# A change to a kernel

A Trainium2 kernel in raw Bass. Each change is traced through the code before it is run; then its result is given, and at the end why.

## The inputs

From the reference program:

~~~python
D_MODEL = 1024
BATCH = 1
SEQ = 256
DEPTH = 1
CHUNK = 64
NORM_EPS = 1e-5
SB_HEADS = 8
SB_HEAD_DIM = 64
SB_WIDTH = SB_HEADS * SB_HEAD_DIM
Q_BLOCK = 128
POOL_WINDOWS = (2, 4, 8, 16)
POOL_GROUPS = len(POOL_WINDOWS)
POOL_GROUP_DIM = 128
POOL_WIDTH = POOL_GROUPS * POOL_GROUP_DIM
MIX_WIDTH = SB_WIDTH + POOL_WIDTH
IN_PROJ_WIDTH = 3 * SB_WIDTH + POOL_WIDTH
N_EXPERTS = 32
TOP_K = 4
D_FF = D_MODEL
SWIGLU_LIMIT = 7.0
SWIGLU_ALPHA = 1.702
EXPERT_BLOCK = 256
kernel_name = "stickbreak_pool_hybrid_moe"
_drawn_inputs = setup_inputs
def setup_inputs(seed: int = 0) -> dict:
    key = jax.random.key(seed)
    ks = jax.random.split(key, 17)
    f32 = jnp.float32
    nrm = lambda k, shape, s: jax.random.normal(k, shape, f32) * s
    L = DEPTH
    return {
        "x": jax.random.normal(ks[0], (BATCH, SEQ, D_MODEL), f32),
        "norm1_g": 1.0 + nrm(ks[1], (L, D_MODEL), 0.02),
        "w_in": nrm(ks[2], (L, D_MODEL, IN_PROJ_WIDTH), D_MODEL ** -0.5),
        "sb_norm_g": 1.0 + nrm(ks[3], (L, SB_WIDTH), 0.02),
        "w_pool": nrm(ks[4], (L, POOL_GROUPS, POOL_GROUP_DIM, POOL_GROUP_DIM), POOL_GROUP_DIM ** -0.5),
        "pool_scale": 1.0 + nrm(ks[5], (L, POOL_GROUPS, POOL_GROUP_DIM), 0.02),
        "w_out": nrm(ks[6], (L, MIX_WIDTH, D_MODEL), MIX_WIDTH ** -0.5),
        "norm2_g": 1.0 + nrm(ks[7], (L, D_MODEL), 0.02),
        "w_router": nrm(ks[8], (L, D_MODEL, N_EXPERTS), D_MODEL ** -0.5),
        "b_router": nrm(ks[9], (L, N_EXPERTS), 0.01),
        "w_gate_up": nrm(ks[10], (L, N_EXPERTS, D_MODEL, 2 * D_FF), D_MODEL ** -0.5),
        "b_gate_up": nrm(ks[11], (L, N_EXPERTS, 2 * D_FF), 0.02),
        "w_down": nrm(ks[12], (L, N_EXPERTS, D_FF, D_MODEL), D_FF ** -0.5),
        "b_down": nrm(ks[13], (L, N_EXPERTS, D_MODEL), 0.02),
        "final_norm_g": 1.0 + nrm(ks[14], (D_MODEL,), 0.02),
    }
def setup_inputs(seed=0):
    import zlib
    import numpy as np
    out = dict(_drawn_inputs(seed))
    spreads = {}
    factors = {'b_router': 2.869, 'b_gate_up': 6.653, 'b_down': 7.547, 'final_norm_g': 2.869}
    for name, (base, spread) in spreads.items():
        noise = np.random.default_rng([zlib.crc32(name.encode()), seed]).standard_normal(out[name].shape)
        drawn = base * np.exp(spread * noise) if base else spread * noise
        out[name] = __import__('jax').numpy.asarray(drawn.astype(out[name].dtype))
    for name, factor in factors.items():
        out[name] = (out[name] * factor).astype(out[name].dtype)
    return out
~~~

## The kernel

This version passes the check below. Parts that the changes do not touch are left out, as marked.

~~~python
from contextlib import ExitStack
import concourse.bass as bass
from concourse import mybir
F32 = mybir.dt.float32
I32 = mybir.dt.int32
BF16 = mybir.dt.bfloat16
ALU = mybir.AluOpType
ACT = mybir.ActivationFunctionType
AX_X = mybir.AxisListType.X
P = 128
EPS = 1e-5
TOP_K = 4
# ... lines 13 to 15 left out
SLOTS = 64
SENTINEL = 2.0e38
TAKEN = 3.0e38
def build(nc, x, norm1_g, w_in, sb_norm_g, w_pool, pool_scale, w_out, norm2_g, w_router, b_router,
          w_gate_up, b_gate_up, w_down, b_down, final_norm_g, out):
    _, S, D = x.shape
# ... lines 22 to 25 left out
    _, NG, GC, _ = w_pool.shape
    HD = 64
    TT = S // P
    KD = D // P
# ... lines 30 to 32 left out
    assert (S, D, F, NIN, NE, SBW, NG, GC) == (256, 1024, 1024, 2048, 32, 512, 4, 128)
    CHUNK = 2048
    RING = 16
    UP_CHUNKS = KD
    DOWN_CHUNKS = KF // 2
    PER_EXPERT = UP_CHUNKS + DOWN_CHUNKS
    BODY = 4
    PAIRS = 5
    FIRST = 2 + 2 * PAIRS
    NLOOP = (NE - FIRST) // BODY
    PER_PAIR, PER_BODY = 2 * PER_EXPERT, BODY * PER_EXPERT
    EXTRA = 6
    PLACES = RING + EXTRA
    FRONT, LATE = [12, 13, 14, 15, 0, 1], [RING + 4, RING + 5]
    BACK = [*range(2, 8), *range(RING, RING + 4), *range(8, 12)]
    ONCE, SIXTH, ONCE_PLACE = 7, 6, PLACES
    FIRST_PLACES = FRONT + [RING + 5, ONCE_PLACE] + BACK + LATE
    SHARED, LAST = 5, 11
    PAIR_PLACES = (FRONT + BACK + LATE)[0::2] + [(FRONT + BACK)[2 * SHARED]]
    ROUND_OF = (0, 1, 2, 3, 8, 9, 4, LAST)
    ROUND = [PAIR_PLACES[p] for p in ROUND_OF]
    QUAD = 4
    assert len(FIRST_PLACES) == PER_PAIR and sorted(ROUND) == list(range(0, RING, 2))
    assert PER_BODY % RING == 0 and UP_CHUNKS == 8 and DOWN_CHUNKS == 4 and (NE - FIRST) % BODY == 0
# ... lines 57 to 63 stand in the diff
    SINGLE_LOAD = 0
    FIRST_PAIR = [(r, c) for r in range(2) for c in range(UP_CHUNKS)]
    FIRST_PAIR += [(r, UP_CHUNKS + c) for r in range(2) for c in range(DOWN_CHUNKS)]
    def first_signals(pair, chunks=PER_PAIR):
        return sum(FIRST_PLACES[n] // 2 == pair for n in range(chunks)
                   if n not in (SIXTH, ONCE) and (n in SINGLE or n % 2 == 0))
    def pair_sem(p):
        return PAIR_PLACES[p & ~1 if p % 6 < UP_CHUNKS // 2 else p] // 2
    def pair_signal(p):
# ... lines 73 to 90 stand in the diff
        slot = slot_of(m)
        c = m % PER_EXPERT
        if c < UP_CHUNKS:
            return slot // QUAD * 2 if c % QUAD == 0 else None
        return slot // 2
    def ring_signals(pair):
# ... lines 97 to 103 stand in the diff
        "wgu": w_gate_up.rearrange("l e d f -> (l e d) f"),
        "wd": w_down.rearrange("l e f d -> (l e f) d"),
        "bgu": b_gate_up.rearrange("l e (r c) -> (l e) r c", c=HALF),
    }
    with ExitStack() as ctx:
# ... lines 109 to 112 left out
        ring = sb("ring", [P, RING * CHUNK])
        w_qk = ring[:, 0:4 * CHUNK].rearrange("p (k n) -> p k n", k=KD)
        w_v = ring[:, 4 * CHUNK:6 * CHUNK].rearrange("p (k n) -> p k n", k=KD)
        w_u = ring[:, 6 * CHUNK:8 * CHUNK].rearrange("p (k n) -> p k n", k=KD)
        w_o = ring[:, 8 * CHUNK:12 * CHUNK].rearrange("p (k n) -> p k n", k=KD)
# ... lines 118 to 126 left out
        scat_one = [late[:, 3584 + S * r:3584 + S * (r + 1)] for r in range(2)]
        area = sb("area", [P, 10240])
        def part(lo, n, a=None):
            v = area[:, lo:lo + n]
            return v if a is None else v.rearrange("p (a b) -> p a b", a=a)
        hT = part(0, KD * S, KD)
        mixT = [xn[:, 1, S * j:S * (j + 1)] for j in range(4)] + [part(S * j, S) for j in range(4)]
        qkT = part(2048, 2048, 8)
        vtok = part(4096, TT * SBW, TT)
        uT = part(5120, NG * (S + 16), NG)
        lw = [part(6208 + 768 * i, 768, 2) for i in range(2)]
        aw = [part(7744 + 768 * i, 768, 2) for i in range(2)]
        win = [part(9280 + 272 * i, 272) for i in range(2)]
        sq = part(9824, S)
        h2T = part(0, KD * S, KD)
        xT = part(0, 1024, KD)
# ... lines 143 to 149 stand in the diff
            c = HALF * (r ^ half)
            return wide[half * SLOTS:(half + 1) * SLOTS, c:c + HALF]
# ... lines 152 to 162 left out
        roots = bias[:, 0:S]
        spread = [bias[:, S + tt * P:S + (tt + 1) * P] for tt in range(TT)]
        row_of, sel = sb("row_of", [P, 2]), sb("sel", [P, P])
        vecs = sb("vecs", [16, P])
        vecT = sb("vecT", [P, 24])
        ident = sb("ident", [P, P])
        masks = sb("masks", [P, 4 * P])
        negtri, negones, before, headmean = [masks[:, P * i:P * (i + 1)] for i in range(4)]
# ... lines 171 to 178 left out
        gateT, bdown, fg = xT[:, 0:2, :], wrouter[:].rearrange("p k e -> p (k e)"), vecs[0:8, :]
        many = [part(0, 4 * S, 4), masks[:].rearrange("p (a b) -> p a b", a=2),
                small.rearrange("p (a b) -> p a b", a=2)]
        iota = sb("iota", [P, S])
# ... lines 183 to 190 left out
        bank = [acc[:, b // 2, (b % 2) * HALF:(b % 2 + 1) * HALF] for b in range(4)]
        bank += [ctx.enter_context(nc.psum_tensor(f"bank{i}", [P, HALF], F32)) for i in range(4, 8)]
        G1, SBG, PSC = vecT[:, 0:8], vecT[:, 8:12], vecT[:, 12:16]
        G2 = vecT[:, 16:24]
        def d_step(src, k):
            return src[:, k * P:(k + 1) * P]
        def by_steps(cols):
            return cols.rearrange("p (q s) -> p s q", s=QUAD)
# ... lines 199 to 203 left out
        vecs_in = [sem(f"vecs_in{i}") for i in range(4)]
# ... lines 205 to 209 left out
        chunk_in = [sem(f"chunk_in{i}") for i in range(PLACES // 2)]
        pickr_ok, diag_ok, lg_s = map(sem, ("pickr_ok", "diag_ok", "lg_s"))
        bias_in = sem("bias_in")
        chunks_used = sem("chunks_used")
# ... lines 214 to 217 left out
        vec_t, vec_c, g1_c = sem("vec_t"), sem("vec_c"), sem("g1_c")
        warm = sem("warm")
        ssq, rtd, rinv, spread_ok, roots_ok, roots_c = map(
            sem, ("ssq", "rtd", "rinv", "spread_ok", "roots_ok", "roots_c"))
# ... lines 222 to 283 left out
        def _(sp):
# ... lines 285 to 289 left out
            for w, col, done in ((w_v, 2 * SBW, wv_in), (w_u, 3 * SBW, wu_in)):
                for c in range(2):
                    sp.dma_start(w[:, 4 * c:4 * c + 4, :],
                                 w_in[0, c * HALF:(c + 1) * HALF, col:col + SBW].rearrange(
                                     "(k p) n -> p k n", p=P)).then_inc(done, 16)
# ... lines 295 to 299 left out
            def load_two(e, c, s, done=None):
                src = rows_of(e, c, 2)
                dst = pair_place(s).rearrange("p (s f) -> p s f", s=src.shape[1])
                sp.dma_start(dst, src).then_inc(chunk_in[s // 2 if done is None else done], 16)
            def load_one(e, c, s, done=None):
                src = rows_of(e, c, 1)
                dst = place(s).rearrange("p (s f) -> p s f", s=src.shape[1])
                sp.dma_start(dst, src).then_inc(chunk_in[s // 2] if done is None else done, 16)
# ... lines 308 to 310 left out
            def free_first(n):
                s = slot_of(n, "first")
                if 0 <= s < 4:
                    sp.wait_ge(qk_ok, 1)
                elif s == 4:
                    sp.wait_ge(v_ok, 1)
                elif s == 6:
                    sp.wait_ge(u_ok, 2)
                elif s == RING:
# ... lines 320 to 322 left out
                elif s == RING + 2:
                    sp.wait_ge(ms_ok, NPAIR)
                elif s in (8, 10):
                    sp.wait_ge(wo_half, 1 + (s - 8) // 2)
                elif s == 11:
                    sp.wait_ge(wo_ok, 4)
                elif s == RING + 4:
# ... lines 330 to 337 stand in the diff
                    free_first(n)
                    load_two(*chunk(n), slot_of(n, "first"))
                load_once(0)
                for n in (20, 21, 22):
                    free_first(n)
                    load_one(*chunk(n), slot_of(n, "first"))
                sp.wait_ge(lg_ok, 2)
                load_once(1)
                for h in range(2):
                    sp.wait_ge(chunks_used, h + 1)
                    load_one(2, h, PAIR_PLACES[0] + h)
                for p in range(1, LAST):
                    sp.wait_ge(chunks_used, 1 + max(n for n in range(PER_PAIR)
                                                    if FIRST_PLACES[n] // 2 == PAIR_PLACES[p] // 2))
                    load_pair(2, p)
# ... lines 353 to 380 stand in the diff
                load_pair(e, LAST)
                for j in (4, 5):
                    sp.wait_ge(chunks_used, e * PER_EXPERT + 2 * ROUND_OF[j] + 2)
# ... lines 384 to 399 stand in the diff
            with sp.Fori(0, NLOOP - 2) as i:
                for r in range(BODY):
# ... lines 402 to 415 stand in the diff
                else:
                    for n in range(2):
                        sp.wait_ge(chunks_used, base + m + n + 1 - RING)
                        src = rows_of(NE - 1, c + n, 1)
                        dst = place(slot_of(m) + n).rearrange("p (s f) -> p s f", s=src.shape[1])
                        sp.dma_start(dst, src).then_inc(
                            last_in[(m - LAST_SINGLE) // 2] if n else chunk_in[slot_of(m) // 2], 16)
# ... lines 423 to 428 left out
        def _(pool):
            g = nc.gpsimd
            g.memset(ident[:], 0.0).then_inc(pool_c, 1)
# ... lines 432 to 434 left out
            g.affine_select(ident[:], ident[:], compare_op=ALU.not_equal, fill=1.0, base=0,
                            pattern=[[-1, P]], channel_multiplier=1).then_inc(consts, 1)
            g.affine_select(negtri[:], negtri[:], compare_op=ALU.is_ge, fill=0.0, base=0,
                            pattern=[[-1, P]], channel_multiplier=1).then_inc(consts, 1)
            g.affine_select(before[:], before[:], compare_op=ALU.is_gt, fill=0.0, base=0,
                            pattern=[[1, P]], channel_multiplier=-1).then_inc(consts, 1)
            g.iota(iota[:], pattern=[[1, S]], base=0, channel_multiplier=0,
                   allow_small_or_imprecise_dtypes=True).then_inc(iota_f, 1)
            g.iota(row_of[:], pattern=[[-32, 2]], base=0, channel_multiplier=1,
                   allow_small_or_imprecise_dtypes=True).then_inc(row_c, 1)
            for tt in range(TT):
                g.iota(gtab[:, tt, :, 2], pattern=[[0, NE // 2 + 1]], base=tt * P,
# ... lines 447 to 453 left out
            for gr in range(NG):
                pool.wait_ge(u_c, gr // 2 + 1)
                src = uT[:, gr, :]
                for lev in range(gr + 1):
# ... lines 458 to 463 left out
                    g.tensor_tensor(dst[:, 16:16 + S], src[:, 16:16 + S], src[:, 16 - w:16 - w + S],
# ... lines 465 to 468 left out
        def _(act):
            a = nc.scalar
            for i, (src, lo, n) in enumerate(((norm1_g, 0, 8), (sb_norm_g, 8, 4),
# ... lines 472 to 478 stand in the diff
            for tt in range(TT):
                act.wait_ge(tr, 2 * tt + 2)
                for k in range(4):
                    a.activation(hT[:, 4 + k, tt * P:(tt + 1) * P],
                                 bank[5 + 2 * tt][:, k * P:(k + 1) * P], ACT.Copy,
                                 scale=G1[:, 4 + k:5 + k]).then_inc(tr_a, 1)
# ... lines 485 to 490 left out
            act.dma_start(wpool[:], w_pool[0].rearrange("g c d -> c g d")).then_inc(wpool_in, 16)
            act.dma_start(wrouter[:].rearrange("p (c s) e -> p c s e", s=4), w_router[0].rearrange(
# ... lines 493 to 498 stand in the diff
                    cols = slice(hf * HALF, (hf + 1) * HALF)
                    a.activation(step_cols(tt, hf * HALF, HALF), by_steps(xn[:, tt, cols]), ACT.Copy).then_inc(ssq, 1)
# ... lines 501 to 520 left out
            def square_out(j):
                act.wait_ge(o_c, j + 1)
                if j >= 1:
# ... lines 524 to 529 stand in the diff
                                 ACT.Copy, scale=PSC[:, g:g + 1]).then_inc(poolT_ok, 1)
            def head_root(j):
                act.wait_ge(ms_ok, j + 1)
                lo = 0 if j >= 2 else S
                a.activation(head_rms(j), bank[4 + j % 2][:, lo:lo + S], ACT.Sqrt,
# ... lines 535 to 602 left out
            def rows_out(used, r):
                act.wait_ge(chunks_used, used)
                lo = (r % 2) * SLOTS
                a.activation(ypair[lo:lo + SLOTS, 0:HALF], BY[0:SLOTS, :], ACT.Copy).then_inc(y_lo, 1)
            def fast_expert(e, r, gains=False):
                fast_sigmoid(e)
                if gains:
                    last_gains()
                fast_hidden(e)
                rows_out((e + 1) * PER_EXPERT, r)
            with act.If(crowded):
# ... lines 614 to 627 left out
                act.wait_ge(chunk_in[(RING + 4) // 2], 16)
# ... lines 629 to 636 left out
            with act.Else():
# ... lines 638 to 655 left out
                act.wait_ge(chunks_used, NE * PER_EXPERT - DOWN_CHUNKS)
                a.activation(ylast(0, 0), BY[0:SLOTS, :], ACT.Copy).then_inc(y30, 1)
                act.wait_ge(chunks_used, NE * PER_EXPERT)
# ... lines 659 to 674 left out
        def _(dve):
# ... lines 676 to 700 left out
            dve.wait_ge(row_c, 1)
            v.tensor_scalar(row_of[64:P, :], row_of[64:P, :], -64.0, None, ALU.add).then_inc(row_c, 1)
# ... lines 703 to 709 stand in the diff
                v.tensor_tensor(
                    hT[:, k:k + n, tt * P:(tt + 1) * P],
                    bank[4 + 2 * tt][:, k * P:(k + n) * P].rearrange("p (k t) -> p k t", k=n),
                    G1[:, k:k + n].unsqueeze(2).to_broadcast([P, n, P]), ALU.mult).then_inc(g1_c, 1)
# ... lines 714 to 716 left out
            for tt in range(TT):
                dve.wait_ge(rtd, tt + 1)
                v.reciprocal(stat[:, 2 + tt:3 + tt], stat[:, 2 + tt:3 + tt]).then_inc(rinv, 1)
                dve.wait_ge(rinv, tt + 1)
# ... lines 721 to 727 stand in the diff
            roots2 = roots.unsqueeze(1).to_broadcast([P, 2, S])
            dve.wait_ge(qk_ok, 1)
            for b in range(2):
                v.scalar_tensor_tensor(out=qkT[:, 2 * b:2 * b + 2, :],
# ... lines 732 to 738 left out
            def frames_out(b):
                dve.wait_ge(u_ok, b + 1)
                v.tensor_tensor(uT[:, 2 * b:2 * b + 2, 16:16 + S],
# ... lines 742 to 763 left out
            def heads_out(j):
                dve.wait_ge(o_ok, j + 1)
                v.tensor_copy(mixT[j], bank[4 + j % 2][:, 0:S]).then_inc(o_c, 1)
            def pool_mix(g):
# ... lines 768 to 770 left out
                dve.wait_ge(win_out, g + 1)
                v.scalar_tensor_tensor(out=uT[:, g, 16:16 + S], in0=w[:, 16:16 + S],
# ... lines 773 to 778 stand in the diff
            dve.wait_ge(consts, 5)
            v.tensor_copy(before_b[:], before[:]).then_inc(wrouter_c, 1)
            v.reduce_sum(stack[:], ident[:].rearrange("p (a e) -> p e a", a=4), AX_X).then_inc(
# ... lines 782 to 896 left out
            def gathered(q, kh, ready, done, src=BM):
                dve.wait_ge(ready, q + 1)
                v.tensor_tensor(xT[:, 4 * kh:4 * kh + 4, :],
                                src[:].rearrange("p (k t) -> p k t", k=4),
                                G2[:, 4 * kh:4 * kh + 4].unsqueeze(2).to_broadcast([P, 4, P]),
                                ALU.mult).then_inc(done, 1)
# ... lines 903 to 914 left out
            def gathered_first(k, n, src, ready, nth, done):
                dve.wait_ge(ready, nth)
                lo = k % 4 * P
                v.tensor_tensor(xT[:, k:k + n, :],
                                src[:, lo:lo + n * P].rearrange("p (k t) -> p k t", k=n),
                                G2[:, k:k + n].unsqueeze(2).to_broadcast([P, n, P]),
                                ALU.mult).then_inc(done, 1)
# ... lines 922 to 940 left out
            def gate_rows():
                dve.wait_ge(gT_ok, 1)
                v.tensor_copy(gateT, bank[3][:, 0:S].rearrange("p (a b) -> p a b", a=TT)).then_inc(gT_c, 1)
# ... lines 944 to 965 left out
            def rows_out(e, r, used=None):
                dve.wait_ge(chunks_used, (e + 1) * PER_EXPERT if used is None else used)
# ... lines 968 to 1001 left out
            def last_pair():
# ... lines 1003 to 1007 left out
                dve.wait_ge(chunks_used, used + DOWN_CHUNKS)
                v.tensor_copy(ylast(0, 1), BY[SLOTS:P, :]).then_inc(y30, 1)
                dve.wait_ge(chunks_used, used + 2 * DOWN_CHUNKS)
                v.tensor_copy(ylast(1, 1), BM[SLOTS:P, :]).then_inc(y31, 1)
            def first_pair():
# ... lines 1013 to 1019 left out
                dve.wait_ge(chunks_used, UP_CHUNKS + 2)
# ... lines 1021 to 1044 left out
            with dve.If(crowded):
# ... lines 1046 to 1080 left out
                for tt in range(TT):
                    v.tensor_copy(acc[:, tt, :].rearrange("p (c q s) -> p c s q", c=2, s=QUAD),
                                  xres[:, tt, :].rearrange("p (c s q) -> p c s q", c=2, s=QUAD)).then_inc(
                        sum_ok, 1)
            with dve.Else():
# ... lines 1086 to 1090 left out
                with dve.Fori(0, NE // 2 - 3) as i:
# ... lines 1092 to 1108 left out
        def _(pe):
# ... lines 1110 to 1114 left out
                    mm(bank[3][:], ones[:], ones[:].unsqueeze(1).to_broadcast([P, 4, P]), start=True)
            pe.wait_ge(ones_c, 1)
# ... lines 1117 to 1130 stand in the diff
                        m = t.transpose(bank[4 + 2 * tt + kh][:, k * P:(k + 1) * P],
                                        d_step(src[:, tt, :], 4 * kh + k), ident[:])
                    m.then_inc(tr, 1)
            def spread_roots():
                pe.wait_ge(spread_ok, 2)
# ... lines 1136 to 1153 stand in the diff
                    m = mm(bank[c // 2][:, (c % 2) * S:(c % 2 + 1) * S],
                           w_qk[:, k, c * P:(c + 1) * P], hT[:, k, :],
                           start=(k == 0 and c % 2 == 0), stop=(k == KD - 1 and c % 2 == 1))
            m.then_inc(qk_ok, 1)
            def project_v(steps):
                for k in steps:
                    if k == 0:
                        pe.wait_ge(vec_c, 2)
# ... lines 1162 to 1168 left out
            def project_u(b, steps=range(KD)):
                for k in steps:
                    if b == 0 and k == 0:
                        pe.wait_ge(wu_in, 32)
                    for c in (2 * b, 2 * b + 1):
                        m = mm(bank[6 + b][:, (c % 2) * S:(c % 2 + 1) * S],
# ... lines 1175 to 1178 left out
            def scores(j):
# ... lines 1180 to 1184 left out
                for h in range(2):
                    mm(zb[h][:, 0:S], kk[h][:, 0:P], q[h], start=True)
                for h in range(2):
                    m = mm(zb[h][:, S:S + P], kk[h][:, P:S], q[h][:, P:S])
                m.then_inc(z_ok, 1)
            def after_sums(j):
                pe.wait_ge(l_ok, 2 * j + 2)
                for h in range(2):
                    zb = bank[2 * (j % 2) + h]
                    lt = lw[j % 2][:, h, :]
                    mm(zb[:, 0:S], negtri[:], lt[:, 0:S])
                    mm(zb[:, P:S], negones[:], lt[:, S:S + P])
                    m = mm(zb[:, S:S + P], negtri[:], lt[:, S:S + P], stop=True)
# ... lines 1198 to 1335 left out
            def gather(q, kh, free, done):
                pe.wait_ge(pickr_ok, q + 1)
                if free is not None:
# ... lines 1339 to 1344 left out
                m.then_inc(done, 1)
            def gather_first(lo, n, dst, done, used=0):
                for k in range(lo, lo + n):
                    for tt in range(TT):
# ... lines 1349 to 1351 left out
                        if used and k == lo and tt == 0:
                            m.then_inc(chunks_used, used)
                m.then_inc(done, 1)
# ... lines 1355 to 1366 left out
            def chunk_wait(i, m, stage):
                slot = slot_of(m, stage)
                if stage == "first" and m == SIXTH:
# ... lines 1370 to 1400 stand in the diff
                if wait_x2:
                    pe.wait_ge(pre_ok, 4)
# ... lines 1403 to 1411 left out
            def up_step(i, n, stage, k, cols, banks=(BG, BU)):
                slot = chunk_wait(i, n, stage)
                for gu, b in enumerate(banks):
                    for hf in range(2):
                        m = mm(b[hf * SLOTS:(hf + 1) * SLOTS, :], xT[:, k, cols],
                               up_w(slot, gu, hf), stop=(k == KD - 1))
                return m
            pe.wait_ge(x0_ok, 1)
            for k in range(EARLY):
                up_step(0, k, "first", k, slice(0, SLOTS))
            def turn_gates():
                pe.wait_ge(gate_ok, 2)
                for tt in range(TT):
                    for r in range(4):
                        m = mm(bank[3][32 * r:32 * (r + 1), tt * P:(tt + 1) * P], gate[:, tt, :], ident[:],
# ... lines 1427 to 1430 left out
            def turn_hidden(e):
                pe.wait_ge(h_ok, e + 1)
                for j in range(4):
                    m = t.transpose(BG[:, j * P:(j + 1) * P], upc[:, j::4], ident[:])
                m.then_inc(hT_ok, 1)
            def first_pair():
                first = [slice(0, SLOTS), slice(SLOTS, 2 * SLOTS)]
                gather_first(2, 2, bank[1], ga_ok, EARLY)
                pe.wait_ge(x0_ok, 2)
                for k in range(EARLY, KD):
# ... lines 1441 to 1449 left out
                    up_step(0, k, "first", k, first[0]).then_inc(chunks_used, 1)
# ... lines 1451 to 1453 left out
                for k in range(KD):
# ... lines 1455 to 1463 left out
                    up_step(0, UP_CHUNKS + k, "first", k, first[1], bank[0:2]).then_inc(chunks_used, 1)
                pe.wait_ge(hT_c, 1)
                for c in range(DOWN_CHUNKS):
                    if c == 2:
                        turn_hidden(1)
                    down_step(c, chunk_wait(0, 2 * UP_CHUNKS + c, "first"))
# ... lines 1470 to 1476 left out
                for c in range(DOWN_CHUNKS):
                    if c == 2:
                        gather(1, 1, xa_ok, gb_ok)
                    down_step(c, chunk_wait(0, 2 * UP_CHUNKS + DOWN_CHUNKS + c, "first"), hid1)
            def down_step(c, slot, src=hidT, dst=BY):
# ... lines 1482 to 1488 left out
                m.then_inc(chunks_used, 1)
# ... lines 1490 to 1513 left out
            def last_pair():
                e = NE - 2
                def up(r):
                    for k in range(KD):
                        slot = last_slot(r, k)
                        for gu, b in ((0, BG), (1, BU)):
                            for hf in range(2):
                                m = mm(b[hf * SLOTS:(hf + 1) * SLOTS, :],
                                       xT[:, k, r * SLOTS:(r + 1) * SLOTS], up_w(slot, gu, hf),
                                       stop=(k == KD - 1))
                        m.then_inc(chunks_used, 1)
# ... lines 1525 to 1529 left out
                up(0)
# ... lines 1531 to 1536 left out
                up(1)
                for c in range(DOWN_CHUNKS):
                    if c == 2:
                        turn_hidden(e + 1)
                    down_step(c, last_slot(0, UP_CHUNKS + c))
                pe.wait_ge(info_c, NE // 2)
                pe.wait_ge(hT_c, e + 2)
                for c in range(DOWN_CHUNKS):
                    if c == 2:
                        combine_one(0, (0,))
                    down_step(c, last_slot(1, UP_CHUNKS + c), hid31, BM)
                combine_one(0, (1,))
                combine_one(1)
            def fast_expert(i, r, q, stage, last=False):
# ... lines 1551 to 1557 stand in the diff
                if halves:
                    pe.wait_ge(xa_ok, q + 1)
                elif r % 2 == 0:
                    pe.wait_ge(xb_ok, q + 1)
                for k in range(KD):
                    if halves and k == 4:
                        pe.wait_ge(xb_ok, q + 1)
                    up_step(i, m0 + k, stage, k, cols).then_inc(chunks_used, 1)
                if r % 2 == 0:
                    combine(q - 1, halves)
                else:
                    gather(q + 1, 0, info_c, ga_ok)
                if last and r % 2:
                    pe.wait_ge(y_lo, e)
                    pe.wait_ge(y_hi, e)
                    pe.wait_ge(uc_ok, e + 1)
                    final_gain()
                turn_hidden(e)
                if r % 2 == 0:
                    pe.wait_ge(pick_ok, q + 2)
                    if last:
                        info_of_each(q + 1)
                    else:
                        slot_info(q + 1)
                else:
                    gather(q + 1, 1, xa_ok, gb_ok)
                pe.wait_ge(hT_c, e + 1)
                for c in range(DOWN_CHUNKS):
# ... lines 1586 to 1597 stand in the diff
                last_pair()
            with pe.Else():
# ... lines 1600 to 1608 left out
                                   stop=(k == 3))
                        m.then_inc(tr, 1)
# ... lines 1611 to 1617 stand in the diff
                            n = FIRST_PAIR.index((r, c))
                            if n == ONCE:
                                pe.wait_ge(swap_in, 16)
                                return RING + 4
                            slot = chunk_wait(i, n, stage)
                            if n == 22:
                                pe.wait_ge(swap_in, 32)
                            return slot
                        return last_slot(r - 2, c) if last else chunk_wait(i, m0 + c, stage)
                    used = (0, UP_CHUNKS)[r] if stage == "first" else PER_EXPERT
                    pe.wait_ge(sel_ok, e + 1)
                    for tt in range(TT):
                        for b in range(4):
# ... lines 1631 to 1634 left out
                            if used and tt == 0 and b == 0:
                                m.then_inc(chunks_used, used)
                        for k in range(KD):
                            slot = at(k)
                            for b in range(4):
                                m = mm(bank[b][:], many[max(0, k // 2 - 1)][:, k if k < 4 else k % 2,
                                                                            tt * P:(tt + 1) * P],
                                       up_w(slot, b // 2, b % 2), stop=(k == KD - 1))
                        m.then_inc(n_up, 1)
                        for hf in range(2):
# ... lines 1645 to 1648 left out
                            for j in range(4):
                                m = t.transpose(BG[:, j * P:(j + 1) * P], upc[:, j::4], ident[:])
# ... lines 1651 to 1653 left out
                        for f in range(KF):
                            slot = at(UP_CHUNKS + f // 2)
                            for hf in range(2):
                                m = mm(bank[5 + hf][:], hidT_all[:, f, :], down_w(slot, f % 2, hf),
                                       start=(f == 0), stop=(f == KF - 1))
                                if stage == "first" and r == 1 and tt == 1 and f == 0 and hf == 0:
                                    m.then_inc(chunks_used, PER_EXPERT - UP_CHUNKS)
# ... lines 1661 to 1674 stand in the diff
        "b_router", "w_gate_up", "b_gate_up", "w_down", "b_down", "final_norm_g"]
def kernel(**inputs):
# ... lines 1677 to 1692 left out
~~~

## The check

Each version is built for the chip and then run in the instruction-level simulator with its race detector on. The run must end, and the outputs must be finite and agree with the reference within bounds. A version can fail by a data race, a semaphore race, a deadlock, NaN or inf, wrong values, a read of memory that it has not written, or a refusal by the build. The simulator fills memory that was never written with NaN and refuses most reads of bytes that still belong to an earlier tile.

## Change 1, to the kernel above

~~~diff
--- before.py
+++ after.py
@@ -57,7 +57,7 @@
     def slot_of(n, stage="ring"):
         if stage == "first":
             return FIRST_PLACES[n]
-        if stage == "pair":
+        if stage in ("second", "pair"):
             return PAIR_PLACES[n // 2] + n % 2
         return ROUND[n // 2 % len(ROUND)] + n % 2
     SINGLE = range(20, 24)
@@ -73,18 +73,24 @@
         return None if p % 6 < UP_CHUNKS // 2 and p % 2 else pair_sem(p)
     def pair_signals(pair, loads=LAST + 1):
         return sum(pair_signal(p) == pair for p in range(loads))
+    def second_signals(pair, loads=LAST + 1):
+        return (sum(PAIR_PLACES[p] // 2 == pair for p in range(loads))
+                + (PAIR_PLACES[SINGLE_LOAD] // 2 == pair))
     def finer_signals(pair):
-        return (sum(pair_sem(p) == pair for p in range(LAST) if pair_signal(p) is None)
-                + (pair_sem(SINGLE_LOAD) == pair))
+        return sum(pair_sem(p) == pair for p in range(LAST) if pair_signal(p) is None)
     def signals(pair):
-        return (first_signals(pair) + PAIRS * pair_signals(pair) + finer_signals(pair)
-                + (ROUND[6] // 2 == pair))
+        return (first_signals(pair) + second_signals(pair) + finer_signals(pair)
+                + (PAIRS - 1) * pair_signals(pair) + sum(ROUND[j] // 2 == pair for j in (0, 2, 6)))
     def loads_of(n, stage):
         if stage == "first":
             return first_signals(slot_of(n, stage) // 2, (n | 1) + 1)
         if stage == "pair":
             pair = pair_sem(n // 2)
-            return first_signals(pair) + finer_signals(pair) + pair_signals(pair, n // 2 + 1)
+            return (first_signals(pair) + second_signals(pair) + finer_signals(pair)
+                    + pair_signals(pair, n // 2 + 1))
+        if stage == "second":
+            pair = PAIR_PLACES[n // 2] // 2
+            return first_signals(pair) + second_signals(pair, n // 2 + 1)
         pair = ring_pair(n)
         return signals(pair) + sum(ring_signal(m) == pair for m in range(0, n + 1, 2))
     def ring_signal(m):
@@ -97,7 +103,9 @@
         return sum(ring_signal(m) == pair for m in range(0, PER_BODY, 2))
     def ring_pair(m):
         return slot_of(m) // QUAD * 2 if m % PER_EXPERT < UP_CHUNKS else slot_of(m) // 2
-    LAST_LOADS = [(0, c, 24 + c) for c in (0, QUAD)] + [(1, 0, 32), (1, QUAD, None)]
+    LAST_FINE = PER_EXPERT
+    LAST_LOADS = [(0, c, 24 + c) for c in range(0, 8, 2)]
+    LAST_LOADS += [(1, c, 32 + c if c < 4 else None) for c in range(0, 8, 2)]
     LAST_LOADS += [(r, 8 + c, 36 + 4 * r + c) for r in range(2) for c in (0, 2)]
     LAST_SINGLE = 40
     rows = {
@@ -143,7 +151,6 @@
         gatec, upc = [part(1024 + HALF * i, HALF) for i in range(2)]
         hid1 = xT[:, 4:8, :]
         diag = [gatec[:, tt * P:(tt + 1) * P] for tt in range(TT)]
-        g2rows = part(7744, 4 * P)[0:2, :]
         wide = sb("wide", [P, D])
         ypair = wide[:]
         def ylast(r, half):
@@ -330,8 +337,8 @@
                     sp.wait_ge(ssq, 10)
             def chunk(n):
                 return FIRST_PAIR[n]
-            def load_pair(e, p):
-                load_two(e + p // 6, p % 6 * 2, PAIR_PLACES[p], pair_sem(p))
+            def load_pair(e, p, done=None):
+                load_two(e + p // 6, p % 6 * 2, PAIR_PLACES[p], done)
             def first_loads():
                 load_one(*chunk(SIXTH), RING + 5, six_in)
                 for n in (0, 2, 4, *range(8, 20, 2)):
@@ -353,28 +360,28 @@
                     if p == 2:
                         sp.wait_ge(chunks_used, SIXTH + 1)
                         load_one(*chunk(23), RING + 5)
-            def pair_loads(e):
+            def pair_loads(e, finer=False):
                 for p in range(LAST + 1):
-                    if p % 6 < UP_CHUNKS // 2 and p % 2 == 0:
+                    up = p % 6 < UP_CHUNKS // 2
+                    if up and p % 2 == 0 and not finer:
                         continue
                     sp.wait_ge(chunks_used, e * PER_EXPERT + (2 * p + 2))
                     if p == SHARED:
                         load_pair(e, LAST)
                     elif p == LAST:
                         load_pair(e + 2, SHARED)
-                    elif pair_signal(p) is None:
+                    elif up and not finer:
                         load_four(e + 2 + p // 6, p % 6 * 2 - 2, PAIR_PLACES[p - 1])
-                    elif p % 6 >= UP_CHUNKS // 2:
-                        load_pair(e + 2, p)
+                    else:
+                        load_pair(e + 2, p, pair_sem(p))
             def load_four(e, c, s):
                 dst = quad_place(s).rearrange("p (s f) -> p s f", s=QUAD)
                 sp.dma_start(dst, rows_of(e, c, QUAD)).then_inc(chunk_in[s // 2], 16)
             def ring_loads():
                 e = FIRST - 2
-                sp.wait_ge(chunks_used, e * PER_EXPERT + 4)
-                load_four(FIRST, 0, ROUND[0])
-                sp.wait_ge(chunks_used, e * PER_EXPERT + 8)
-                load_four(FIRST, QUAD, ROUND[2])
+                for j in range(4):
+                    sp.wait_ge(chunks_used, e * PER_EXPERT + 2 * j + 2)
+                    load_two(FIRST, 2 * j, ROUND[j], ROUND[j & ~1] // 2)
                 sp.wait_ge(chunks_used, e * PER_EXPERT + 10)
                 load_two(FIRST + 1, 0, ROUND[6])
                 sp.wait_ge(chunks_used, e * PER_EXPERT + 2 * SHARED + 2)
@@ -384,16 +391,21 @@
                     load_two(FIRST, 2 * j, ROUND[j])
                 sp.wait_ge(chunks_used, e * PER_EXPERT + PER_PAIR)
                 load_two(FIRST + 1, 2, ROUND[7], ROUND[6] // 2)
-            def load_expert(e, m0, begun=0):
-                for c in range(begun, UP_CHUNKS, QUAD):
+            def load_expert(e, m0, begun=0, finer=False):
+                for c in range(begun, UP_CHUNKS, 2 if finer else QUAD):
+                    if finer:
+                        sp.wait_ge(chunks_used, e * PER_EXPERT + (c + 2) - RING)
+                        load_two(e, c, slot_of(m0 + c))
+                        continue
                     sp.wait_ge(chunks_used, e * PER_EXPERT + (c + QUAD) - RING)
                     load_four(e, c, slot_of(m0 + c))
                 for c in range(UP_CHUNKS, PER_EXPERT, 2):
                     sp.wait_ge(chunks_used, e * PER_EXPERT + (c + 2) - RING)
                     load_two(e, c, slot_of(m0 + c))
             first_loads()
-            with sp.Fori(0, PAIRS - 1) as i:
-                pair_loads(i * 2 + 2)
+            pair_loads(2, True)
+            with sp.Fori(0, PAIRS - 2) as i:
+                pair_loads(i * 2 + 4)
             ring_loads()
             for r in range(1, BODY):
                 load_expert(FIRST + r, r * PER_EXPERT, max(0, RING - PER_EXPERT) if r == 1 else 0)
@@ -402,14 +414,11 @@
                     load_expert(i * BODY + (FIRST + BODY + r), r * PER_EXPERT)
             base = NE - BODY
             for r in range(2):
-                load_expert(base + r, r * PER_EXPERT)
+                load_expert(base + r, r * PER_EXPERT, 0, r * PER_EXPERT >= LAST_FINE)
             base *= PER_EXPERT
             for r, c, m in LAST_LOADS:
                 if m is None:
-                    load_four(base // PER_EXPERT + 2 + r, c, RING)
-                elif c < UP_CHUNKS:
-                    sp.wait_ge(chunks_used, base + m + QUAD - RING)
-                    load_four(base // PER_EXPERT + 2 + r, c, slot_of(m))
+                    load_two(base // PER_EXPERT + 2 + r, c, RING + c - QUAD)
                 elif m < LAST_SINGLE:
                     sp.wait_ge(chunks_used, base + m + 2 - RING)
                     load_two(base // PER_EXPERT + 2 + r, c, slot_of(m))
@@ -472,7 +481,6 @@
                                               (pool_scale, 12, 4))):
                 v = src[0, :, :] if len(src.shape) == 3 else src.rearrange("l (r c) -> (l r) c", c=P)
                 act.dma_start(vecs[lo:lo + n, :], v).then_inc(vecs_in[i], 16)
-            act.dma_start(g2rows, norm2_g.rearrange("l (r c) -> (l r) c", c=4 * P)).then_inc(vecs_in[3], 16)
             act.wait_ge(edge_c, 3)
             a.activation(stat[:, 15:16], epsc[:], ACT.Sqrt).then_inc(warm, 1)
             act.wait_ge(vec_c, 1)
@@ -493,6 +501,9 @@
                 "(c p s) e -> p c s e", p=P, s=4)).then_inc(
                 wrouter_in, 16)
             act.dma_start(brow[:], b_router.broadcast_to([P, NE])).then_inc(brow_in, 16)
+            act.dma_start(G2.rearrange("p (c s) -> p c s", s=QUAD), norm2_g[0].rearrange(
+                "(c p s) -> p c s", p=P, s=QUAD)).then_inc(vecs_in[3], 16)
+            act.wait_ge(vec_t, 2)
             act.dma_start(fg, final_norm_g.rearrange("(r c) -> r c", c=P)).then_inc(fg_in, 16)
             for tt in range(TT):
                 for hf in range(2):
@@ -524,6 +535,7 @@
                     act.wait_ge(ms_ok, j)
                 a.activation(sq[:], mixT[j], ACT.Square).then_inc(sq_ok, 1)
             def pooled_out(b):
+                act.wait_ge(vec_c, 2)
                 act.wait_ge(pool_ok, b + 1)
                 for g in (2 * b, 2 * b + 1):
                     a.activation(mixT[4 + g], bank[6 + b][:, (g % 2) * S:(g % 2 + 1) * S],
@@ -703,7 +715,7 @@
             dve.wait_ge(row_c, 2)
             choose_bias(0)
             dve.wait_ge(vec_t, 1)
-            v.tensor_copy(vecT[:, 0:16], bank[0][:, 0:16]).then_inc(vec_c, 1)
+            v.tensor_copy(G1, bank[0][:, 0:8]).then_inc(vec_c, 1)
             dve.wait_ge(vec_c, 1)
             def first_half(tt, k, n):
                 dve.wait_ge(tr, 2 * tt + 1)
@@ -721,7 +733,7 @@
                 v.tensor_scalar(spread[tt], ident[:], stat[:, 2 + tt:3 + tt], -1.0, ALU.mult,
                                 ALU.mult).then_inc(spread_ok, 1)
             dve.wait_ge(vec_t, 2)
-            v.tensor_copy(G2, bank[4][:, 0:8]).then_inc(vec_c, 1)
+            v.tensor_copy(vecT[:, 8:16], bank[6][:, S + 8:S + 16]).then_inc(vec_c, 1)
             dve.wait_ge(roots_ok, 1)
             v.tensor_copy(roots, bank[6][:, 0:S]).then_inc(roots_c, 1)
             dve.wait_ge(roots_c, 1)
@@ -773,6 +785,7 @@
                                        scalar=1.0 / WINDOWS[g], in1=uT[:, g, 16:16 + S],
                                        op0=ALU.mult, op1=ALU.subtract).then_inc(mix_ok, 1)
             dve.wait_ge(vec_c, 2)
+            dve.wait_ge(vecs_in[3], 16)
             dve.wait_ge(wrouter_in, 16)
             v.tensor_tensor(wrouter[:], wrouter[:], G2.unsqueeze(2).to_broadcast([P, KD, NE]),
                             ALU.mult).then_inc(wrouter_c, 1)
@@ -1117,14 +1130,9 @@
             keep_warm(8)
             pe.wait_ge(consts, 5)
             def turn_vecs():
-                for i in range(3):
-                    pe.wait_ge(vecs_in[i], 16)
-                t.transpose(bank[0][:, 0:16], vecs[:], ident[0:16, 0:16]).then_inc(vec_t, 1)
-            def turn_g2():
-                pe.wait_ge(vecs_in[3], 16)
-                for s in range(4):
-                    m = t.transpose(bank[4][:, s:8:4], g2rows[:, s::4], ident[0:2, 0:2])
-                m.then_inc(vec_t, 1)
+                pe.wait_ge(vecs_in[1], 16)
+                pe.wait_ge(vecs_in[2], 16)
+                t.transpose(bank[6][:, S:S + 16], vecs[:], ident[0:16, 0:16]).then_inc(vec_t, 1)
             def turn(src, tt, halves=(0, 1)):
                 for kh in halves:
                     for k in range(4):
@@ -1136,18 +1144,18 @@
                 for tt in range(TT):
                     m = mm(bank[6][:, tt * P:(tt + 1) * P], negones[:], spread[tt], start=True, stop=True)
                 m.then_inc(roots_ok, 1)
+            pe.wait_ge(vecs_in[0], 16)
+            t.transpose(bank[0][:, 0:8], vecs[0:8, :], ident[0:8, 0:8]).then_inc(vec_t, 1)
             for tt in range(TT):
                 pe.wait_ge(x_in[tt], 16)
                 turn(xn, tt)
-                if tt == 0:
-                    turn_vecs()
             for k in range(KD):
                 if k < 4 and k % 2 == 0:
                     pe.wait_ge(g1_c, 2 + k // 2)
                 if k == 4:
-                    turn_g2()
                     pe.wait_ge(tr_a, 8)
                 if k == 6:
+                    turn_vecs()
                     spread_roots()
                 pe.wait_ge(wqk_in[k], 16)
                 for c in range(8):
@@ -1370,31 +1378,34 @@
                     pe.wait_ge(six_in, 16)
                 elif stage == "first" and m == ONCE:
                     pe.wait_ge(once_in, 32)
-                elif stage == "first":
+                elif stage in ("first", "second"):
                     pe.wait_ge(chunk_in[slot // 2], 16 * loads_of(m, stage))
                 elif stage == "pair":
                     pair = pair_sem(m // 2)
                     pe.wait_ge(chunk_in[pair], i * (16 * pair_signals(pair)) + 16 * loads_of(m, stage))
+                elif stage == "end":
+                    pair = ring_pair(m) if m < LAST_FINE else slot // 2
+                    pe.wait_ge(chunk_in[pair], 16 * last_signals(pair, m))
                 else:
                     pair = ring_pair(m)
                     pe.wait_ge(chunk_in[pair], i * (16 * ring_signals(pair)) + 16 * loads_of(m, stage))
                 return slot
             ring_at = {(r, c + n): m if m is None else m + n for r, c, m in LAST_LOADS
-                       for n in range(QUAD if c < UP_CHUNKS else 2)}
+                       for n in range(2)}
             def last_signals(pair, m):
-                sent = [ring_pair(n) for n in range(0, 24, 2) if ring_signal(n) is not None]
+                sent = [ring_signal(n) if n < LAST_FINE else slot_of(n) // 2 for n in range(0, min(m + 1, 24), 2)]
                 sent += [slot_of(n) // 2 for r, c, n in LAST_LOADS if n is not None and n <= m]
                 return signals(pair) + (NLOOP - 1) * ring_signals(pair) + sent.count(pair)
             def last_slot(r, c):
                 m = ring_at[r, c]
                 if m is None:
-                    pair = RING // 2
+                    pair = (RING + c - QUAD) // 2
                     pe.wait_ge(chunk_in[pair], 16 * (signals(pair) + 1))
                     return RING + c - QUAD
                 if m > LAST_SINGLE and m % 2:
                     pe.wait_ge(last_in[(m - LAST_SINGLE) // 2], 16)
                     return slot_of(m)
-                pair = slot_of(m) // 2 if c >= UP_CHUNKS else slot_of(m) // QUAD * 2
+                pair = slot_of(m) // 2
                 pe.wait_ge(chunk_in[pair], 16 * last_signals(pair, m))
                 return slot_of(m)
             def combine(q, wait_x2=False):
@@ -1551,7 +1562,7 @@
                 e = q * 2 + r % 2
                 m0 = r * PER_EXPERT
                 cols = slice((r % 2) * SLOTS, (r % 2 + 1) * SLOTS)
-                halves = stage == "pair" and r == 0
+                halves = stage in ("second", "pair") and r == 0
                 pe.wait_ge(sel_ok, e + 1)
                 add_bias(BG, 0)
                 add_bias(BU, 64)
@@ -1586,12 +1597,14 @@
                     down_step(c, chunk_wait(i, m0 + UP_CHUNKS + c, stage))
             def fast_body(i, experts=BODY, last=False):
                 for r in range(experts):
-                    fast_expert(i, r, i * 2 + (FIRST // 2 + r // 2), "ring", last)
+                    fast_expert(i, r, i * 2 + (FIRST // 2 + r // 2), "end" if last else "ring", last)
             with pe.If(roomy):
                 first_pair()
-                with pe.Fori(0, PAIRS) as i:
+                for r in range(2):
+                    fast_expert(0, r, 1, "second")
+                with pe.Fori(0, PAIRS - 1) as i:
                     for r in range(2):
-                        fast_expert(i, r, i + 1, "pair")
+                        fast_expert(i, r, i + 2, "pair")
                 with pe.Fori(0, NLOOP - 1) as i:
                     fast_body(i)
                 fast_body(NLOOP - 1, 2, True)
@@ -1611,7 +1624,7 @@
                 pe.wait_ge(n_acc, 4)
                 pe.wait_ge(tr_c, 10)
                 def all_tokens(i, r, stage, last=False):
-                    e = {"first": r, "pair": i * 2 + (2 + r), "ring": i * BODY + (FIRST + r)}[stage]
+                    e = {"first": r, "second": 2 + r, "pair": i * 2 + (4 + r)}.get(stage, i * BODY + (FIRST + r))
                     m0 = r * PER_EXPERT
                     def at(c):
                         if stage == "first":
@@ -1661,14 +1674,16 @@
                         m.then_inc(n_y, 1)
                 for r in range(2):
                     all_tokens(0, r, "first")
-                with pe.Fori(0, PAIRS) as i:
+                for r in range(2):
+                    all_tokens(0, r, "second")
+                with pe.Fori(0, PAIRS - 1) as i:
                     for r in range(2):
                         all_tokens(i, r, "pair")
                 with pe.Fori(0, NLOOP - 1) as i:
                     for r in range(BODY):
                         all_tokens(i, r, "ring")
                 for r in range(BODY):
-                    all_tokens(NLOOP - 1, r, "ring", r >= 2)
+                    all_tokens(NLOOP - 1, r, "end", r >= 2)
                 pe.wait_ge(n_acc, 4 * NE + 4)
                 final_gain()
 _INS = ["x", "norm1_g", "w_in", "sb_norm_g", "w_pool", "pool_scale", "w_out", "norm2_g", "w_router",
~~~

### Trace

1. Hunks in order.
- `slot_of`: "second" shares the "pair" places.
- `second_signals`, `finer_signals`, `signals`, `loads_of`: new counts on `chunk_in`.
- `LAST_FINE = 12`; `LAST_LOADS` becomes two-chunk entries.
- `g2rows` (area 7744) removed.
- `load_pair` gets `done`; `pair_loads` gets `finer`; `ring_loads` uses four `load_two`; `load_expert` gets `finer`.
- SP runs `pair_loads(2, True)`, then 3 trips; the last loads use `load_two`.
- ACT: G2 arrives by DMA straight into `vecT[:, 16:24]` on `vecs_in[3]`; new waits on `vec_t` 2 and `vec_c` 2.
- DVE: copies `bank[0][:, 0:8]`, then `bank[6][:, S+8:S+16]`; new wait on `vecs_in[3]`.
- PE: transposes `vecs[0:8]` early into bank 0; `turn_vecs` at k=6 goes into bank 6.
- PE: "second" and "end" stages in `chunk_wait`, `last_signals`, `last_slot`, the loops and `all_tokens`.

2. Places. `PAIR_PLACES` = 12,14,0,2,4,6,16,18,8,10,20,6. `ROUND` = 12,14,0,2,8,10,4,6. Expert 2 is now loaded with `done=None`, so p=1 signals semaphore 7. "second" waits on `PAIR_PLACES[n // 2] // 2`, which is 7 for n=2. p=0 comes as two `load_one` on semaphore 6, and the extra term in `second_signals` makes the wait cover both. Place 6 gets p=5 and later p=11 on semaphore 3: `second_signals(3, 6)` is 1 and `(3, 12)` is 2. These agree.

3. Expert 4. `pair_loads(2, True)` sends p=0 and p=1 both to semaphore 6, p=2 and 3 to 0, p=6 and 7 to 8, p=8 and 9 to 4. `finer_signals` adds one on each of 6, 0, 8, 4, and `pair_signals` gives one more. At i=0 PE waits for first + second + 1 + 1, both loads. A middle trip, i=2, adds one per `load_four`: correct. Each load waits for `chunks_used` of e*12+2p+2, after the old contents are consumed.

4. Trips. SP: e=2, then 4, 6, 8, which load experts 4 to 11; `ring_loads` takes e=10. PE: q=1, then q=2 to 5, experts 2 to 11. Consistent with `FIRST` = 12.

5. Ring entry. j=0,1 signal 6 and j=2,3 signal 0, one more each than the quad count; ROUND[6] signals 2 once more. `signals` adds (0, 2, 6). Could the j=0 load on semaphore 6 satisfy PE's wait for chunks 2 and 3 of expert 10? That wait's value was already reached when PE passed chunk 0's wait on the same semaphore, so the new increment supplies nothing.

6. End body. `load_expert(29, 12, 0, True)` sends m=12 to slot 4 (sem 2), 14 to 6 (3), 16 to 12 (6), 18 to 14 (7). `last_signals` for m=16 counts n=0 and n=16 on semaphore 6: two. m=20: n=4 and n=20 on 0: two. m=14: one on 3, beyond the four body signals of m=46. m=0 counts one. SP's wait for m=12 is base-2, which frees the previous body's m=44,45; for m=16 it is base+2. The counts hold.

7. Last loads. m=24,26,28,30 use slots 8,10,4,6 with waits base+10,12,14,16. m=32,34 use 12,14 with base+18,20. The `None` entries go to slots 16 and 18 on semaphores 8 and 9, and `last_slot` picks (RING+c-4)//2 = 8,8,9,9. m=36,38 wait base+22,24. m=40 on semaphore 4 counts n=8,24,40: three. `ring_at` over two per entry covers c=0..11. The crowded path names e = 2+r, 4+2i+r, and the default for "end" is i*4+12+r: the right experts.

8. G2 layout. Formerly column c*4+s held norm2[c*512+4p+s]; the DMA's `(c p s) -> p c s` gives the same. It writes columns 16:24 while DVE writes 0:16, so the bytes are disjoint. DVE's `wait_ge(vecs_in[3], 16)` precedes the first printed use. PSC on ACT now sits behind `vec_c` 2.

9. `vecs[0:8]` is overwritten by `fg`. The k=6 transpose still reads all 16 rows, and `act.wait_ge(vec_t, 2)` holds the DMA until it completes. Could that wait close a cycle? PE reaches k=6 after `tr_a` 8, which ACT has already issued, and `turn_vecs` comes before `wait_ge(spread_ok, 2)`. It needs only two input DMAs, so no cycle appears.

10. Bank 0: DVE copies G1 before `first_half`, and PE enters bank 0 at k=0 only after `g1_c` 2. That closes the first copy.

11. Bank 6 at k=6. Is the earlier DVE reading of the tt=1 transposes over? PE waited for `g1_c` 3 at k=2; the calls of `first_half` are left out, but hT 0..3 must be complete by then. Next, PE runs `t.transpose(bank[6][:, S:S + 16], ...)` with `vec_t` to 2, and then `spread_roots`: `pe.wait_ge(spread_ok, 2)` followed by matmuls into `bank[6][:, tt * P:(tt + 1) * P]`. DVE meanwhile issues its two `spread_ok` instructions, waits for `vec_t` 2 and runs `v.tensor_copy(vecT[:, 8:16], bank[6][:, S + 8:S + 16])`.

12. What orders that copy against the matmuls? Both `spread_ok` increments come from DVE instructions before the copy. `vec_c` 2, which the copy raises, is next awaited by PE in `project_v`, not in `spread_roots`, whose lines are all printed. `roots_ok` orders only the later roots copy. So as soon as the transpose completes, PE may write columns 0:255 of bank 6 on all 128 partitions while DVE reads columns 264:271 of the same bank and quadrants.

13. Do disjoint columns save it? The Trainium skill's PSUM page says a TensorE write and a VectorE read in one bank and quadrant collide even at disjoint columns, and that guarding must go by bank × quadrant. The removed version transposed G2 into bank 4 while the roots went to bank 6, so this overlap is new. Bytes do not overlap, so the values alone would survive a byte-only view.

14. Weighing. The load counting, places, trip numbers and G2 layout close. The one fault is the unordered DVE read of bank 6 beside the `spread_roots` matmuls, early and on both routing paths. It has no ordering edge on any schedule. The forecast is a PSUM bank conflict reported as a data race; the remaining doubt is whether the detector counts disjoint columns.

Verdict before the run: it fails with a data race (chance of passing: 30 in 100).

### Result

The version failed with a data race.

~~~text
PsumBankConflict: PSUM bank conflict (core 0): DVE READ(bank6) and the earlier PE WRITE(bank6) both use PSUM bank 6, partitions 0-31, and nothing orders them: the earlier instruction is PE instruction #76 and engine DVE is only synchronized with PE instructions through #74.
Prior Instruction I-1526 :  PE Matmult out=[dt.float32@bank6_set+128:[[512, 128], [1, 128]]] in=[dt.float32@bias_set+384:[[512, 128], [1, 128]], dt.float32@masks_set+128:[[512, 128], [1, 128]]] start_tensor_calc=True stop_tensor_calc=True tile_size=(128, 128) tile_position=(0, 0)  update:S[roots_ok]++1
Current Instruction I-894 : DVE TensorCopy wait:S[vec_t]>=2 out=[dt.float32@vecT_set+8:[[24, 128], [1, 8]]] in=[dt.float32@bank6_set+264:[[512, 128], [1, 8]]]  update:S[vec_c]++1
~~~

## Trying a fix

Steps 11 to 13 found this fault. The message's I-1526 is the tt = 1 matmul of `spread_roots`, at bank6+128; I-894 is DVE's copy from bank6+264 into `vecT` columns 8 to 15. PE has to wait for `vec_c` 2 before its first roots matmul.

~~~diff
--- before.py
+++ after.py
@@ -1142,4 +1142,5 @@
             def spread_roots():
                 pe.wait_ge(spread_ok, 2)
+                pe.wait_ge(vec_c, 2)
                 for tt in range(TT):
                     m = mm(bank[6][:, tt * P:(tt + 1) * P], negones[:], spread[tt], start=True, stop=True)
~~~

The copy raises `vec_c` to 2 on completion, so both roots matmuls now follow its read of bank 6. No cycle arises: the copy needs `vec_t` 2, raised by `turn_vecs` just before, and DVE work already required by `spread_ok` 2. No count or space changes. The remaining risk is a fault that the early stop hid, in the new load counts or in left-out uses of SBG and G2; the trace's recount makes the first unlikely. Chance of passing: 83 in 100.

The patched version passed the check.

The pass confirms that the copy and the roots matmuls were the conflict and that the new wait creates no deadlock; the patched version was not run on a chip. The patch cures the fault: it orders the copy before every roots write. It gives up only the overlap of those matmuls with the copy, and the load scheme and the G2 load stay. `pe.wait_ge(vec_c, 2)` in `project_v` is now redundant.

## Why change 1 failed

The deciding rule is in the Trainium skill's PSUM page: guard by bank × quadrant, since a TensorE write and a VectorE read that run at the same time collide even at disjoint columns. Before the change, `roots` had bank 6 to itself at this point: `turn_g2` wrote bank 4, and `vecs` went to bank 0.

A chip can be harmed: the two accesses can coincide, with error 1004 and wrong gains read into `SBG` and `PSC`. No chip run is shown.

The trace in hindsight. Steps 11 to 13 decided it, and they hold. The result settles step 14's doubt whether disjoint columns count: the checker counts them. Recounting the places, the load counts of experts 2 to 11, the `ROUND` entries, the `LAST_LOADS` waits and the three loads on semaphore 4 at m=40 gives the trace's values. Step 11 leaned on left-out `first_half` calls for the older DVE reads of bank 6; the finding did not need them. The trace named no second fault, and the patched version passed with the changed load scheme in place.

To carry over. When a small transpose result is moved into spare columns of a PSUM bank, check that its reader on another engine is ordered against every access that a different engine makes to that bank and quadrant, later matmuls included, not only against the transpose that it reads.
